# A change to a kernel

A Trainium2 kernel in Tile for eight cores. Each change is traced through the code before it is run; then its result is given, and at the end why.

## The inputs

From the reference program:

~~~python
D_MODEL = 1024
BATCH = 1
SEQ = 2048
DEPTH = 1
HEAD_DIM = 64
A_HEADS = D_MODEL // 128
B_HEADS = D_MODEL // 256
C_HEADS = D_MODEL // 256
A_DIM = A_HEADS * HEAD_DIM
B_DIM = B_HEADS * HEAD_DIM
C_DIM = C_HEADS * HEAD_DIM
D_MIX = A_DIM + B_DIM + C_DIM
IN_SPLITS = (A_DIM, A_DIM, A_DIM, A_HEADS, 2 * B_DIM, B_DIM, B_HEADS, B_HEADS, B_DIM, C_DIM, C_DIM, C_DIM, C_DIM)
IN_WIDTH = 3 * A_DIM + A_HEADS + 4 * B_DIM + 2 * B_HEADS + 4 * C_DIM
Q_BLOCK = 128
MLSTM_CHUNK = 64
HGRN_CHUNK = 16
MLSTM_CONV = 4
FFN_CONV = 3
D_FF = ((8 * D_MODEL // 3 + 255) // 256) * 256
EPS = 1e-6
kernel_name = "hymba_fox_mlstm_hgrn2_trunk"
_drawn_inputs = setup_float32
def setup_float32(seed: int = 0) -> dict:
    key = jax.random.key(0)
    ks = jax.random.split(key, 16)
    f32 = jnp.float32
    nrm = lambda k, shape, s: jax.random.normal(k, shape, f32) * s
    gate_offsets = jnp.concatenate([
        jnp.zeros((3 * A_DIM,), f32), jnp.linspace(1.0, 4.0, A_HEADS, dtype=f32),
        jnp.zeros((3 * B_DIM + B_HEADS,), f32), jnp.linspace(3.0, 6.0, B_HEADS, dtype=f32),
        jnp.zeros((B_DIM + 4 * C_DIM,), f32)])
    return {
        "x": nrm(ks[0], (BATCH, SEQ, D_MODEL), 1.0),
        "lb_logits": nrm(ks[1], (DEPTH, C_DIM), 0.5),
        "norm_mix_g": 1.0 + nrm(ks[2], (DEPTH, D_MODEL), 0.02),
        "w_in": nrm(ks[3], (DEPTH, D_MODEL, IN_WIDTH), D_MODEL ** -0.5),
        "b_in": nrm(ks[4], (DEPTH, IN_WIDTH), 0.02) + gate_offsets,
        "a_q_g": 1.0 + nrm(ks[5], (DEPTH, HEAD_DIM), 0.02),
        "a_k_g": 1.0 + nrm(ks[6], (DEPTH, HEAD_DIM), 0.02),
        "b_conv_w": nrm(ks[7], (DEPTH, MLSTM_CONV, 2 * B_DIM), MLSTM_CONV ** -0.5),
        "out_g": 1.0 + nrm(ks[8], (DEPTH, D_MIX), 0.02),
        "w_out": nrm(ks[9], (DEPTH, D_MIX, D_MODEL), D_MIX ** -0.5),
        "norm_ffn_g": 1.0 + nrm(ks[10], (DEPTH, D_MODEL), 0.02),
        "w_up": nrm(ks[11], (DEPTH, D_MODEL, 2 * D_FF), D_MODEL ** -0.5),
        "ffn_conv_w": nrm(ks[12], (DEPTH, FFN_CONV, 2 * D_FF), FFN_CONV ** -0.5),
        "ffn_conv_b": nrm(ks[13], (DEPTH, 2 * D_FF), 0.02),
        "w_down": nrm(ks[14], (DEPTH, D_FF, D_MODEL), D_FF ** -0.5),
    }
def setup_float32(seed=0):
    import zlib
    import numpy as np
    out = dict(_drawn_inputs(seed))
    spreads = {}
    factors = {'a_q_g': 5.271, 'a_k_g': 5.204, 'out_g': 4.353, 'norm_ffn_g': 4.767, 'ffn_conv_b': 4.729}
    for name, (base, spread) in spreads.items():
        noise = np.random.default_rng([zlib.crc32(name.encode()), seed]).standard_normal(out[name].shape)
        drawn = base * np.exp(spread * noise) if base else spread * noise
        out[name] = __import__('jax').numpy.asarray(drawn.astype(out[name].dtype))
    for name, factor in factors.items():
        out[name] = (out[name] * factor).astype(out[name].dtype)
    return out
def setup_inputs():
    return {k: jnp.asarray(v).astype(jnp.bfloat16) for k, v in setup_float32(0).items()}
~~~

## The kernel

This version passes the check below. Parts that the changes do not touch are left out, as marked.

~~~python
import concourse.bass as bass
import concourse.tile as tile
from concourse import mybir
from concourse.kernels.custom_comms.mesh import (
    tile_mesh_allgather_device,
    tile_mesh_alltoall_device,
)
BF = mybir.dt.bfloat16
HF = mybir.dt.float16
F32 = mybir.dt.float32
ALU = mybir.AluOpType
ACTF = mybir.ActivationFunctionType
AX = mybir.AxisListType
# ... lines 14 to 19 left out
def kernel(tc, ins, outs):
    nc = tc.nc
    V, S, G, T, SY = nc.vector, nc.scalar, nc.gpsimd, nc.tensor, nc.sync
# ... lines 23 to 26 left out
    with (
        tc.tile_pool(name="wbig", bufs=1) as wp,
        tc.tile_pool(name="cst", bufs=1) as cp,
        tc.tile_pool(name="per", bufs=1) as ap,
        tc.tile_pool(name="psB", bufs=2, space=bass.MemoryType.PSUM) as pB,
        tc.tile_pool(name="psC", bufs=1, space=bass.MemoryType.PSUM) as pC,
    ):
        pA_cm = tc.tile_pool(name="psA", bufs=2, space=bass.MemoryType.PSUM)
        pA = pA_cm.__enter__()
        rot_cm = tc.tile_pool(name="rot", bufs=2)
        rp = rot_cm.__enter__()
        att_cm = tc.tile_pool(name="att", bufs=1, side="right")
        tp = att_cm.__enter__()
# ... lines 40 to 46 left out
        def psB(dt=F32):
            n = 512 if dt == F32 else 1024
            t = pB.tile([128, n], dt, name="psb", tag="psb")
            return t
        def psC(tag):
            return pC.tile([128, 512], F32, name="psc" + tag, tag="psc" + tag)
        def act(out_, in_, f, **k):
            return S.activation(out_, in_, f, **k)
        def stt(out_, in0, sc, in1, op0, op1):
            return V.scalar_tensor_tensor(out=out_, in0=in0, scalar=sc, in1=in1, op0=op0, op1=op1)
        def ts(out_, in0, s1, s2, op0, op1=ALU.bypass, eng=None):
            return (eng or V).tensor_scalar(out=out_, in0=in0, scalar1=s1, scalar2=s2, op0=op0, op1=op1)
        def tt(out_, a, b, op, eng=None):
            return (eng or V).tensor_tensor(out=out_, in0=a, in1=b, op=op)
        def mm(o, l, r, start, stop):
            return T.matmul(o, l, r, start=start, stop=stop, skip_group_check=True)
# ... lines 63 to 73 left out
        S.dma_start(out=rowsA[0:8, :].rearrange("h (u d) -> h u d", u=2),
                    in_=b_in[0, 0:1024].rearrange("(u h d) -> h u d", u=2, h=8))
        S.dma_start(out=rowsA[8:16, :], in_=rowsof(ins["norm_mix_g"], 0, 1024))
        wA = wp.tile([128, 28800], BF, name="wA", tag="wA")
# ... lines 78 to 117 left out
        ident = cp.tile([128, 128], BF, name="ident")
        G.memset(ident[:], 0.0)
        G.affine_select(out=ident[:], in_=ident[:], compare_op=ALU.not_equal, fill=1.0, base=0,
                        pattern=[[-1, 128]], channel_multiplier=1)
        identf = cp.tile([128, 128], F32, name="identf")
        G.memset(identf[:], 0.0)
        G.affine_select(out=identf[:], in_=identf[:], compare_op=ALU.not_equal, fill=1.0, base=0,
                        pattern=[[-1, 128]], channel_multiplier=1)
# ... lines 126 to 133 left out
        epst = cp.tile([128, 1], F32, name="epst")
# ... lines 135 to 137 left out
        G.affine_select(out=mQK[:], in_=mQK[:], compare_op=ALU.is_ge, fill=NEG, base=0,
                        pattern=[[-1, 128]], channel_multiplier=1)
        mKQ = cp.tile([128, 128], BF, name="mKQ")
        G.memset(mKQ[:], 0.0)
        G.affine_select(out=mKQ[:], in_=mKQ[:], compare_op=ALU.is_ge, fill=NEG, base=0,
                        pattern=[[1, 128]], channel_multiplier=-1)
        triu = cp.tile([128, 128], F32, name="triu")
        G.affine_select(out=triu[:], in_=onesf[:], compare_op=ALU.is_ge, fill=0.0, base=0,
                        pattern=[[1, 128]], channel_multiplier=-1)
        tbl = cp.tile([128, 8, 8], F32, name="tbl")
        G.affine_select(out=tbl[:], in_=onesf[:, 0:64].rearrange("p (a b) -> p a b", a=8),
                        compare_op=ALU.is_gt, fill=0.0, base=0,
                        pattern=[[1, 8], [-1, 8]], channel_multiplier=0)
        mrow = cp.tile([128, 8], F32, name="mrow")
# ... lines 152 to 179 left out
        def tnorm(src, n, gcol, dst, pool, hook=None):
# ... lines 181 to 184 left out
            ps = psC("b")
# ... lines 186 to 213 left out
        for hp in range(4):
            ps = psA()
# ... lines 216 to 226 left out
            for j in range(2):
                h = hp * 2 + j
                stt(sndh[:, h, 0:256], ps[:, j * 512:j * 512 + 256], cv[:, h:h + 1], rs[:, j * 256:(j + 1) * 256],
                    ALU.add, ALU.mult)
        def logsig(o_, xin, shape, nm):
            a = rp.tile(shape, F32, name=nm + "a")
            m = rp.tile(shape, F32, name=nm + "m")
            act(a[:], xin, ACTF.Abs)
            act(a[:], a[:], ACTF.Exp, scale=-1.0)
            act(a[:], a[:], ACTF.Ln, bias=1.0)
            ts(m[:], xin, 0.0, None, ALU.min)
            tt(o_, m[:], a[:], ALU.subtract)
        zf = tp.tile([128, 2, 8], F32, name="zf")
        for rt in range(2):
            psv = psA()
            ps, pf = psv[:, 0:512], psv[:, 512:1024]
            for k in range(8):
                mm(ps, hT[:, k, 3 + rt * 128:131 + rt * 128], wg[1][:, k, 0:512], k == 0, k == 7)
            for k in range(8):
                mm(pf[:, 0:8], hT[:, k, 3 + rt * 128:131 + rt * 128], wg[1][:, k, 512:520], k == 0, k == 7)
            tt(snd[:, :, 256 + rt * 64:320 + rt * 64], ps.rearrange("p (h d) -> p h d", h=8),
               biasN[:, 0:512].rearrange("p (h d) -> p h d", h=8), ALU.add)
            tt(zf[:, rt, :], pf[:, 0:8], biasN[:, 512:520], ALU.add)
        lfa = tp.tile([128, 2, 8], F32, name="lfa")
        logsig(lfa.rearrange("p a b -> p (a b)"), zf[:].rearrange("p a b -> p (a b)"), [128, 16], "lga")
        V.tensor_copy(snd32[:, :, 192:194], lfa.rearrange("p t h -> p h t"))
        rcv32 = tp.tile([128, 8, 194], F32, name="rcv")
        rcv = rcv32[:].bitcast(BF)
        rcvh = rcv32[:].bitcast(HF)
        tile_mesh_alltoall_device(tc, rcv32[:], snd32[:], "R P S F -> S P R F", replica_groups=GROUPS)
        p0_cm.__exit__(None, None, None)
        bc_cm = tc.tile_pool(name="bc", bufs=1, reuse_waits="tile")
        bp = bc_cm.__enter__()
# ... lines 260 to 264 left out
        for li, m in enumerate(LV):
            cb = bp.tile([128, 128], BF, name=f"cb{m}", tag="cb", bufs=2)
            pat = [[-m, 128 // m], [0, m]] if m > 1 else [[-1, 128]]
            patn = [[m, 128 // m], [0, m]] if m > 1 else [[1, 128]]
            i_ = G.affine_select(out=cb[:], in_=ones[:], compare_op=ALU.is_ge, fill=0.0, base=0,
                            pattern=pat, channel_multiplier=1)
            tc.keep_in_program_order(i_)
            G.affine_select(out=cb[:], in_=cb[:], compare_op=ALU.is_ge, fill=0.0, base=m - 1,
                            pattern=patn, channel_multiplier=-1)
            tt(lmask[:, li, :], cbp[:], cb[:], ALU.subtract, eng=G)
            G.affine_select(out=lmask[:, li, :], in_=lmask[:, li, :], compare_op=ALU.is_gt, fill=0.0, base=0,
# ... lines 276 to 278 left out
        pQ_cm = tc.tile_pool(name="psQ", bufs=2, space=bass.MemoryType.PSUM, reuse_waits="tile")
        pQ = pQ_cm.__enter__()
        def psQ(tag):
            return pQ.tile([128, 512], F32, name="psq" + tag, tag="psq" + tag)
        gw = cp.tile([128, 8, 36], BF, name="gw")
        G.memset(gw[:], 0.0)
        G.tensor_copy(gw[:, :, 0:4], wg[2][:, :, 768:772])
        G.tensor_copy(gw[:, :, 32:36], wg[2][:, :, 772:776])
        zb = bp.tile([128, 4, 259], HF, name="zb")
        for j in range(4):
            ps = psB()
            for k in range(8):
                mm(ps[:, 0:259], wg[2][:, k, j * 128:(j + 1) * 128], hT[:, k, 0:259], k == 0, k == 7)
            act(zb[:, j, :], ps[:, 0:259], ACTF.Identity, bias=cv[:, 8 + j:9 + j])
        ts(zb[:, :, 0:3], zb[:, :, 0:3], flag, None, ALU.mult)
        pg = psB()
# ... lines 295 to 298 left out
        ts(giT[:], pg[0:4, 0:256], cv[0:4, 49:50], None, ALU.add)
        ts(gfT[:], pg[32:36, 0:256], cv[32:36, 49:50], None, ALU.add)
        dgw = bp.tile([128, 4, 4, 128], BF, name="dgw", tag="t4")
        for j in (2, 3, 0, 1):
            for tap in range(4):
                ts(dgw[:, j, tap, :], ident[:], cv[:, 32 + tap * 4 + j:33 + tap * 4 + j], None, ALU.mult, eng=G)
        qa = [tp.tile([128, 512], HF, name=f"qa{t}") for t in range(4)]
        ka = [tp.tile([128, 512], HF, name=f"ka{t}") for t in range(4)]
        va = tp.tile([128, 16, 65], BF, name="va")
        G.memset(va[:, :, 64:65], 1.0)
        V.tensor_copy(va[:, :, 0:64].rearrange("p (r t) d -> p r t d", t=2),
                      rcv[:, :, 256:384].rearrange("p r (t d) -> p r t d", t=2))
        lf = tp.tile([128, 16], F32, name="lf")
        ts(lf[:].rearrange("p (r t) -> p r t", t=2), rcv32[:, :, 192:194], 1.0 / 16, None, ALU.mult)
        pc_ = psQ("2")
        mm(pc_[:, 0:16], triu[:], lf[:], True, True)
        mm(pc_[:, 16:32], onesf[:], lf[:], True, True)
        tot = tp.tile([128, 17], F32, name="tot")
        V.memset(tot[:, 0:1], 0.0)
        totc = tp.tile([128, 16], F32, name="totc")
        V.tensor_copy(totc[:], pc_[:, 16:32])
        V.tensor_tensor_scan(out=tot[:, 1:17], data0=onesf[:, 0:16], data1=totc[:], initial=0.0,
                             op0=ALU.mult, op1=ALU.add)
        negc = tp.tile([128, 16], F32, name="negc")
        stt(negc[:], pc_[:, 0:16], -1.0, tot[:, 0:16], ALU.mult, ALU.subtract)
        csp = tp.tile([128, 16, 3], HF, name="csp")
        for i in range(3):
            V.tensor_copy(csp[:, :, i], negc[:])
            if i < 2:
                tt(negc[:], negc[:], csp[:, :, i], ALU.subtract)
        for t in range(4):
            V.memset(qa[t][64:128, :], 0.0)
            V.memset(ka[t][64:128, :], 0.0)
            V.memset(qa[t][96:99, :], 16.0)
            V.memset(ka[t][64:66, :], 16.0)
            r0, c0 = 4 * (t % 2), 128 * (t // 2)
            ts(qa[t][0:64, :].rearrange("p (r c) -> p r c", r=4), rcvh[0:64, r0:r0 + 4, c0:c0 + 128],
               cv[0:64, 48:49], 0.125, ALU.mult, ALU.mult)
            ts(ka[t][0:64, :].rearrange("p (r c) -> p r c", r=2), rcvh[64:128, 2 * t:2 * t + 2, 0:256],
               cv[64:128, 48:49], None, ALU.mult)
            pr = psQ("1")
            for b in range(4):
                mm(pr[96:99, b * 128:(b + 1) * 128], csp[:, t * 4 + b, :], ident[:], True, True)
            S.copy(ka[t][96:99, :], pr[96:99, 0:512])
        tc.no_sync_barrier()
        nmx = tp.tile([128, 16, 4], F32, name="nmx")
        V.memset(nmx[:], -NEG)
        mhl = tp.tile([128, 16, 2], HF, name="mhl")
        nm = tp.tile([128, 16], F32, name="nm")
        ys = [tp.tile([64, 8, 128], BF, name=f"ys{p}") for p in range(2)]
# ... lines 349 to 353 left out
        def rowmax(t):
            for b in range(4):
                L = (block(t, b) + 1) * 128
                for c in range(0, L, 512):
                    w = min(512, L - c)
                    diag = c + w == L
                    ps = psQ("1")
                    mm(ps[:, 0:w], qa[t][:, b * 128:(b + 1) * 128], ka[c // 512][:, 0:w], True, not diag)
                    if diag:
                        mm(ps[:, w - 128:w], ident[:], mQK[:], False, True)
                    V.tensor_reduce(out=nmx[:, t * 4 + b, c // 512:c // 512 + 1], in_=ps[:, 0:w], axis=AX.X,
                                    op=ALU.max, negate=True)
                    yield
            ib = slice(t * 4, t * 4 + 4)
            V.tensor_reduce(out=nm[:, ib], in_=nmx[:, ib, :], axis=AX.X, op=ALU.min)
            ts(nm[:, ib], nm[:, ib], 1.0 / 16, None, ALU.mult)
            V.tensor_copy(mhl[:, ib, 0], nm[:, ib])
            tt(mhl[:, ib, 1], nm[:, ib], mhl[:, ib, 0], ALU.subtract)
# ... lines 372 to 390 stand in the diff
            so = tp.tile([65, 512], BF, name="so")
            act(so[:], po[0:65, :], ACTF.Square, scale=sc65[:])
            pss = psQ("2")
            mm(pss[0:64, :], ones[0:65, 0:64], so[:], True, True)
            ry = tp.tile([64, 512], F32, name="ry")
            act(ry[:], pss[0:64, :], ACTF.Ln)
            act(ry[:], ry[:], ACTF.Exp, scale=-0.5)
            r0 = 4 * (t % 2)
            stt(ys[t // 2][:, r0:r0 + 4, :], po[0:64, :].rearrange("p (r c) -> p r c", r=4), cv[0:64, 50:51],
                ry[:].rearrange("p (r c) -> p r c", r=4), ALU.mult, ALU.mult)
        def merge(*gens):
            gens = list(gens)
            while gens:
                for g_ in list(gens):
                    if next(g_, "end") == "end":
                        gens.remove(g_)
        yTa = [ap.tile([128, 4, 128], BF, name=f"yTa{p}") for p in range(2)]
        def send_y(p):
            with tc.collective(replica_groups=GROUPS, shared_outs=[yTa[p][:]], sems=1, stream=f"y{p}") as cc:
                (recv,) = cc.sems
                inc = cc.remote_dma_broadcast_einops(yTa[p][:], ys[p][:], remote_sem=recv,
                                                     rearrange="R (c p) S f -> S (R p) c f", sizes={"c": 4, "p": 16})
                cc.wait_inc(recv, inc, acquire=[yTa[p][:]])
        merge(rowmax(0))
        v1 = bp.tile([128, 2, 4, 65], BF, name="v1")
        G.memset(v1[:, :, :, 64:65], 1.0)
        vC = bp.tile([128, 2, 256], BF, name="vC")
        zo = bp.tile([128, 2, 512], BF, name="zo")
        for rt in range(2):
            hs = slice(3 + rt * 128, 131 + rt * 128)
            ps = psB()
            for k in range(8):
                mm(ps[:, 0:256], hT[:, k, hs], wg[2][:, k, 512:768], k == 0, k == 7)
            for k in range(8):
                mm(ps[:, 256:512], hT[:, k, hs], wg[2][:, k, 776:1032], k == 0, k == 7)
            tt(v1[:, rt, :, 0:64], ps[:, 0:256].rearrange("p (h d) -> p h d", h=4),
               biasN[:, 520:776].rearrange("p (h d) -> p h d", h=4), ALU.add)
            tt(zo[:, rt, 0:256], ps[:, 256:512], biasN[:, 776:1032], ALU.add)
            ps2 = psB()
            for k in range(8):
                mm(ps2[:], hT[:, k, hs], wg[3][:, k, 512:1024], k == 0, k == 7)
            tt(vC[:, rt, :], ps2[:, 0:256], biasN[:, 1032:1288], ALU.add)
            tt(zo[:, rt, 256:512], ps2[:, 256:512], biasN[:, 1288:1544], ALU.add)
        xf = bp.tile([128, 1040], F32, name="xf", tag="prX")
# ... lines 435 to 438 left out
        for j in range(2):
            ps = psB()
            for k in range(8):
                mm(ps[:, 0:256], wg[3][:, k, j * 128:(j + 1) * 128], hT[:, k, 3:259], k == 0, k == 7)
            act(xq[:, j, :], ps[:, 0:256], ACTF.Identity, bias=cv[:, 12 + j:13 + j])
            ps = psB()
            for k in range(8):
                mm(ps[:, 0:256], wg[3][:, k, 256 + j * 128:384 + j * 128], hT[:, k, 3:259], k == 0, k == 7)
            b_ = cv[:, 14 + j:15 + j]
            act(fa[:, j, :], ps[:, 0:256], ACTF.Abs, bias=b_)
            ts(fmn[:, j, :], ps[:, 0:256], b_, 0.0, ALU.add, ALU.min)
            ts(fmx[:, j, :], ps[:, 0:256], b_, 0.0, ALU.add, ALU.max)
        wu1 = wp.tile([128, NU1, 2, 8, 256], BF, name="wu1", tag="wA")
        wusrc = ins["w_up"][0].rearrange("(k p) (u j c) -> p u k j c", p=128, u=2, c=256)
        def load_up(dst, d0, j0, j1):
            for j in range(j0, j1):
                for u in range(2):
                    SY.dma_start(out=dst[:, d0 + j - j0, u], in_=wusrc[:, u, :, j, :])
        load_up(wu1, 0, 0, NU1)
        def silu(o_, xin, n, nm):
            e = rp.tile([128, n], F32, name=nm + "e", tag="f2k" if n <= 512 else "f4k", bufs=4 if n <= 512 else 1)
            act(e[:], xin, ACTF.Exp, scale=-1.0)
            act(e[:], e[:], ACTF.Ln, bias=1.0)
            act(e[:], e[:], ACTF.Exp, scale=-1.0)
# ... lines 463 to 466 left out
        sgv = sg[:].rearrange("p (t c) -> p t c", t=2)
        tt(sgv[:, :, 256:512], sgv[:, :, 256:512], zo[:, :, 256:512], ALU.mult, eng=G)
        for rt in range(2):
            tt(sgv[:, rt, :], sgv[:, rt, :], outgN[:], ALU.mult, eng=G)
        qkB = bp.tile([128, 4, 256], BF, name="qkB")
        def conv_qk(p):
            pcv_ = psB()
            for q in range(2):
                j = 2 * p + q
                for tap in range(4):
                    mm(pcv_[:, q * 256:q * 256 + 256], dgw[:, j, tap, :], zb[:, j, tap:tap + 256], tap == 0, tap == 3)
            silu(qkB[:, 2 * p:2 * p + 2, :].rearrange("p a b -> p (a b)"), pcv_[:], 512, "qk")
        conv_qk(1)
# ... lines 480 to 484 left out
        V.tensor_tensor_scan(out=FT[:], data0=onesf[0:4, 0:1].to_broadcast([4, 256]), data1=lfB[:], initial=0.0,
                             op0=ALU.mult, op1=ALU.add)
        tt(gT[0:4, :], giT[:], FT[:], ALU.subtract)
        GT = bp.tile([4, 256], F32, name="GT")
        V.tensor_tensor_scan(out=GT[:], data0=gT[0:4, :], data1=gT[0:4, :], initial=NEG,
# ... lines 490 to 492 left out
        gN = bp.tile([128, 2, 68], F32, name="gN")
        pq = psB()
        for rt in range(2):
            T.transpose(pq[:, rt * 128:rt * 128 + 128], gT[:, rt * 128:(rt + 1) * 128], identf[:])
        V.tensor_copy(gN[:], pq[:, 0:256].rearrange("p (t c) -> p t c", t=2)[:, :, 0:68])
        DG = bp.tile([4, 8], F32, name="DG")
        ts(DG[:, 0:4], identf[0:4, 0:4], GT[:, 255:256], None, ALU.mult)
        ts(DG[:, 4:8], identf[0:4, 0:4], FT[:, 255:256], None, ALU.mult)
        pbc = psB()
# ... lines 502 to 509 left out
        pk = psB(BF)
        for rt in range(2):
            for ti in range(2):
                T.transpose(pk[:, rt * 256 + ti * 128:rt * 256 + ti * 128 + 128],
                            qkB[:, 2 + ti, rt * 128:(rt + 1) * 128], ident[:])
        S.copy(kNB[:], pk[:, 0:512].rearrange("p (t c) -> p t c", t=2))
        wS = bp.tile([128, 2, 4], F32, name="wS")
        tt(wS[:], gN[:, :, 0:4], scl[:, 0:4].unsqueeze(1).to_broadcast([128, 2, 4]), ALU.subtract)
        act(wS[:], wS[:], ACTF.Exp)
        vw = bp.tile([128, 2, 4, 65], BF, name="vw")
        for rt in range(2):
            stt(vw[:, rt], v1[:, rt], 0.125, wS[:, rt, :].unsqueeze(2).to_broadcast([128, 4, 65]), ALU.mult, ALU.mult)
        pU = psB()
        for h in range(4):
            qs = slice(64 * (h % 2), 64 * (h % 2) + 64)
            ti = h // 2
            for rt in range(2):
                mm(pU[qs, ti * 65:ti * 65 + 65], kNB[:, rt, h * 64:(h + 1) * 64], vw[:, rt, h, :], rt == 0, rt == 1)
        V.tensor_copy(pay[:, 0:130], pU[:, 0:130])
        act(fa, fa, ACTF.Exp, scale=-1.0)
        act(fa, fa, ACTF.Ln, bias=1.0)
        tt(fmn[:], fmn[:], fa, ALU.subtract)
        tt(fmx[:], fmx[:], fa, ALU.add)
        kC = bp.tile([128, 2, 256], BF, name="kC")
        act(kC[:], fmx[:], ACTF.Exp, scale=-1.0)
# ... lines 535 to 537 left out
        for j in range(2):
            V.tensor_tensor_scan(out=Bc[:, j, :], data0=onesf[:, 0:1].to_broadcast([128, 256]), data1=fmn[:, j, :],
                                 initial=0.0, op0=ALU.mult, op1=ALU.add)
        V.tensor_copy(pay32[:, 137:139], Bc[:, :, 255:256].rearrange("p a b -> p (a b)"))
        EK = rp.tile([128, 512], BF, name="El", tag="b1k", bufs=4)
        for j in range(2):
            act(EK[:, j * 256:(j + 1) * 256], Bc[:, j, :], ACTF.Exp, scale=-1.0, bias=Bc[:, j, 255:256])
# ... lines 545 to 547 left out
        pk2 = psB(BF)
        for rt in range(2):
            for ti in range(2):
                T.transpose(pk2[:, rt * 256 + ti * 128:rt * 256 + ti * 128 + 128],
                            kd[:, ti, rt * 128:(rt + 1) * 128], ident[:])
        S.copy(kNC[:], pk2[:, 0:512].rearrange("p (t c) -> p t c", t=2))
        pS = psB()
        for h in range(4):
            qs = slice(64 * (h % 2), 64 * (h % 2) + 64)
            ti = h // 2
            for rt in range(2):
                mm(pS[qs, ti * 64:ti * 64 + 64], kNC[:, rt, h * 64:(h + 1) * 64], vC[:, rt, h * 64:(h + 1) * 64],
                   rt == 0, rt == 1)
        V.tensor_copy(pay[:, 130:258], pS[:, 0:128])
        AGr32 = tp.tile([128, 8, 140], F32, name="AGr", tag="snd")
        AGr = AGr32[:].bitcast(BF)
        tile_mesh_allgather_device(tc, AGr32[:], pay32[:], "R P F -> S P R F", replica_groups=GROUPS,
                                   stream="st")
        rst = bp.tile([128, 4, 8], F32, name="rst")
        shf = bp.tile([128, 4, 8], F32, name="shf")
        V.memset(rst[:], 1.0)
        V.memset(rst[:, :, 0:1], 0.0)
        V.memset(shf[:], 0.0)
        yTb = ap.tile([128, 4, 256], BF, name="yTb")
        def side():
            pcn = psC("b")
            for li in range(9):
                m = 256 >> (li + 1) if li < 8 else 0
                R = rp.tile([128, 2, 256], BF, name="Rl", tag="b1k", bufs=4)
                if li < 8:
                    npr = 512 // (2 * m)
                    Bv = Bc[:].rearrange("p a b -> p (a b)").rearrange("p (n u m) -> p n u m", u=2, m=m)
                    Dl = rp.tile([128, 512], F32, name="Dl", tag="f2k", bufs=4)
                    Dv2 = Dl[:].rearrange("p (n w) -> p n w", w=2 * m)
                    Dv = Dl[:].rearrange("p (n u m) -> p n u m", u=2, m=m)
                    tt(Dv2, Bc[:].rearrange("p a b -> p (a b)").rearrange("p (n w) -> p n w", w=2 * m),
                       Bv[:, :, 0, m - 1:m].to_broadcast([128, npr, 2 * m]), ALU.subtract, eng=G)
                    E = rp.tile([128, 512], BF, name="El", tag="b1k", bufs=4)
                    Ev = E[:].rearrange("p (n u m) -> p n u m", u=2, m=m)
                    act(Ev[:, :, 0, :], Dv[:, :, 0, :], ACTF.Exp, scale=-1.0)
                    act(Ev[:, :, 1, :], Dv[:, :, 1, :], ACTF.Exp)
# ... lines 589 to 593 left out
                yield
                rts = [1] if li == 0 else [0, 1]
                pv_ = [psB(), psB()]
                Ac = rp.tile([128, 2, 512], BF, name="Ac", tag="Ac", bufs=2)
                for u in range(2):
                    qs = slice(64 * u, 64 * u + 64)
                    for rt in rts:
                        rs_ = slice(rt * 128, rt * 128 + 128)
                        ls_ = slice(0, 128) if li == 0 else rs_
# ... lines 603 to 606 left out
                yield
                for u in range(2):
                    msk = None if li == 0 else lmask[:, li - 1:li, :].to_broadcast([128, 4, 128])
                    av = Ac[:, u, :].rearrange("p (g t) -> p g t", g=4)
                    if li == 0:
                        S.copy(Ac[:, u, 256:512], pv_[u][:, 256:512])
                    elif u == 0:
                        tt(av, pv_[u].rearrange("p (g t) -> p g t", g=4), msk, ALU.mult)
                    else:
                        Au = rp.tile([128, 512], BF, name="Au", bufs=2)
                        S.copy(Au[:], pv_[u][:])
                        tt(av, Au[:].rearrange("p (g t) -> p g t", g=4), msk, ALU.mult)
                yield
                for rt in rts:
                    lt = 0 if li == 0 else rt
                    for h in range(4):
                        ao = rt * 256 + (h // 2) * 128
                        mm(pcn[:, rt * 256 + h * 64:rt * 256 + 64 + h * 64], Ac[:, h % 2, ao:ao + 128],
                           vC[:, lt, h * 64:(h + 1) * 64], li == 0 and h == 0, False)
            EB = rp.tile([128, 512], BF, name="El", tag="b1k", bufs=4)
# ... lines 627 to 632 stand in the diff
            ts(sp[:], GT[:], -1.0, None, ALU.mult)
            for base in (0, 32, 64):
                V.tensor_copy(Ng[base:base + 4, :], sp[:])
                if base < 64:
                    tt(sp[:], sp[:], Ng[base:base + 4, :], ALU.subtract)
            sel = bp.tile([96, 4, 128], BF, name="sel")
            selc = bp.tile([96, 4], F32, name="selc")
# ... lines 640 to 646 stand in the diff
                qs = slice(64 * (h % 2), 64 * (h % 2) + 64)
                ti = h // 2
                pl = psB()
                for st, co, t0, n in ((0, 0, 0, 256), (1, 256, 128, 128)):
                    o_ = pl[:, co:co + n]
                    mm(o_, sel[:, h, :], Ng[:, t0:t0 + n], st == 0, False)
                    mm(pl[:, co:co + 128], ident[:], mKQ[:], False, True)
                D = rp.tile([128, 384], BF, name="D", tag="b1k", bufs=4)
                act(D[:, 0:256], pl[:, 0:256], ACTF.Exp, bias=gN[:, 0, h:h + 1])
                act(D[:, 256:384], pl[:, 256:384], ACTF.Exp, bias=gN[:, 1, h:h + 1])
                yield
                psx = psB()
                for st, co, t0, n in ((0, 0, 0, 256), (1, 256, 128, 128)):
                    mm(psx[:, co:co + n], qkB[qs, 2 + ti, st * 128:(st + 1) * 128], qkB[qs, ti, t0:t0 + n], True, True)
                A = rp.tile([128, 384], BF, name="Am", tag="Am", bufs=4)
                Am.append(A)
                stt(A[:], psx[:, 0:384], 0.125, D[:], ALU.mult, ALU.mult)
                yield
            for rt in range(2):
                pnum = psB()
                for h in range(4):
                    o_ = pnum[:, h * 65:h * 65 + 65]
                    if rt == 0:
                        mm(o_, Am[h][:, 0:128], v1[:, 0, h, :], True, True)
                    else:
                        mm(o_, Am[h][:, 128:256], v1[:, 0, h, :], True, False)
                        mm(o_, Am[h][:, 256:384], v1[:, 1, h, :], False, True)
# ... lines 674 to 772 stand in the diff
                for h in range(4):
                    mm(pi[:, h * 65:h * 65 + 65], qkB[:, h // 2, rs_], Cpz[:, h, :], True, True)
                n1 = rp.tile([128, 4, 65], F32, name="n1", tag="f2k", bufs=4)
                n2 = rp.tile([128, 4, 65], F32, name="n2", tag="f2k", bufs=4)
                tt(n1[:], numB[:, rt], a1[:, rt, :].unsqueeze(2).to_broadcast([128, 4, 65]), ALU.mult)
                tt(n2[:], pi[:, 0:260].rearrange("p (h d) -> p h d", h=4),
                   a2[:, rt, :].unsqueeze(2).to_broadcast([128, 4, 65]), ALU.mult)
                tt(n1[:], n1[:], n2[:], ALU.add)
                yield
                dn = rp.tile([128, 4], F32, name="dn")
                act(dn[:], n1[:, :, 64], ACTF.Abs)
                tt(dn[:], dn[:], thr[:, rt, :], ALU.max)
                V.reciprocal(dn[:], dn[:])
                tt(obc[:, rt, 0:256].rearrange("p (h d) -> p h d", h=4), n1[:, :, 0:64],
                   dn[:].unsqueeze(2).to_broadcast([128, 4, 64]), ALU.mult)
# ... lines 788 to 806 stand in the diff
                for g_ in list(gens):
                    if next(g_, "end") == "end":
                        gens.remove(g_)
                yield
        def chain(*gens):
            for g_ in gens:
                yield from g_
        def attention():
            yield from zipped(rowmax(1), probs(0))
            yield from zipped(chain(rowmax(2), rowmax(3)), probs(1))
            send_y(0)
# ... lines 818 to 824 stand in the diff
        fp = fp_cm.__enter__()
        wu2 = fp.tile([128, 11 - NU1, 2, 8, 256], BF, name="wu2")
        load_up(wu2, 0, NU1, 11)
        x1 = fp.tile([128, 8, 256], BF, name="x1")
        h2 = ap.tile([128, 8, 256], HF, name="h2", tag="hT")
        def out_proj(p, tiles):
            cs = slice(p * 128, p * 128 + 128)
            for ki in range(8):
                kk = ki if p == 0 else (ki + 4) % 8
                for c in range(8):
                    r_ = yTa[p][:, kk, :] if kk < 4 else yTb[:, kk - 4, cs]
                    mm(tiles[c // 4][:, (c % 4) * 128:(c % 4) * 128 + 128], wo[:, kk, c * 128:(c + 1) * 128], r_,
                       ki == 0 and c % 4 == 0, ki == 7)
            for c4 in range(2):
                tt(x1[:, c4 * 4:c4 * 4 + 4, cs], tiles[c4].rearrange("p (c n) -> p c n", c=4),
                   xT[:, c4 * 4:c4 * 4 + 4, 3 + p * 128:131 + p * 128], ALU.add)
            tnorm(x1[:, :, cs], 128, 24, h2[:, :, cs], fp)
# ... lines 842 to 844 left out
        def up_mm(j, pj, cs):
            for u in range(2):
                for k in range(8):
                    js = slice((j % 2) * 128, (j % 2) * 128 + 128)
                    wt = wu1[:, j // 2, u, k, js] if j // 2 < NU1 else wu2[:, j // 2 - NU1, u, k, js]
                    mm(pj[:, u, :], wt, h2[:, k, cs], k == 0, k == 7)
        def conv(j, pj, n, a):
            for u in range(2):
                jj = j + 22 * u
                pu = pj[:, u, :]
                act(a[:, u, 0:n], pu, ACTF.Identity, scale=cw[:, 2, jj:jj + 1], bias=cw[:, 3, jj:jj + 1])
                stt(a[:, u, 1:n], pu[:, 0:n - 1], cw[:, 1, jj:jj + 1], a[:, u, 1:n], ALU.mult, ALU.add)
                stt(a[:, u, 2:n], pu[:, 0:n - 2], cw[:, 0, jj:jj + 1], a[:, u, 2:n], ALU.mult, ALU.add)
        def glu(j, a, c0, n):
            sl = fp.tile([128, 256], BF, name="slg", bufs=2)
            act(sl[:, 2:n], a[:, 0, 2:n], ACTF.Silu)
            tt(ga[:, j, c0 + 2:c0 + n], sl[:, 2:n], a[:, 1, 2:n], ALU.mult, eng=G)
        pv2 = psC("b")[:].bitcast(BF)
        T.transpose(pv2[:, 0:88], rows2[:], ident[0:88, 0:88])
        T.transpose(pv2[:, 128:216], rows3[:], ident[0:88, 0:88])
        V.tensor_copy(cw[:, 0:2, :].rearrange("p a b -> p (a b)"), pv2[:, 0:88])
        V.tensor_copy(cw[:, 2:4, :].rearrange("p a b -> p (a b)"), pv2[:, 128:216])
        out_proj(0, [psB(), psB()])
        att_cm.__exit__(None, None, None)
        fq_cm = tc.tile_pool(name="ffn2", bufs=1, side="right", reuse_waits="tile")
# ... lines 870 to 874 left out
        out_proj(1, [psQ("2"), psQ("2")])
        tc.keep_in_program_order(S.preload_act_table_set("silu_and_others"))
        pQ_cm.__exit__(None, None, None)
        pF_cm = tc.tile_pool(name="psF", bufs=4, space=bass.MemoryType.PSUM, reuse_waits="tile")
        pF = pF_cm.__enter__()
        for j in range(22):
            ps = pF.tile([128, 512], F32, name="psu", tag="psu")
            pj = ps.rearrange("p (u c) -> p u c", u=2)
            a = fp.tile([128, 2, 256], F32, name="cva", bufs=3)
            up_mm(j, pj, slice(0, 256))
            S.copy(uh[:, j], pj[:, :, 254:256])
            conv(j, pj, 256, a)
            G.tensor_copy(pcv[:, j], a[:, :, 0:2])
            glu(j, a, 0, 256)
        def patch(prev, nj):
            pt_ = fp.tile([128, 2, 22], F32, name="pt_")
            w1v = cw[:, 1, :].rearrange("p (u j) -> p u j", u=2)[:, :, 0:nj]
            w0v = cw[:, 0, :].rearrange("p (u j) -> p u j", u=2)[:, :, 0:nj]
            for col, pc_i, wv in ((0, 1, w1v), (0, 0, w0v), (1, 1, w0v)):
                tt(pt_[:, :, 0:nj], prev(pc_i), wv, ALU.mult)
                pv_ = pcv[:, 0:nj, :, col].rearrange("p j u -> p u j")
                tt(pv_, pv_, pt_[:, :, 0:nj], ALU.add)
            slp = fp.tile([128, 22, 2], F32, name="slp")
            act(slp[:, 0:nj], pcv[:, 0:nj, 0, :], ACTF.Silu)
            tt(ga[:, 0:nj, 0:2], slp[:, 0:nj], pcv[:, 0:nj, 1, :], ALU.mult)
        uhr = fp.tile([128, 8, 88], F32, name="uhr", tag="sq")
        tile_mesh_allgather_device(tc, uhr[:], uh[:].rearrange("p j u c -> p (j u c)"), "R P F -> S P R F",
                                   replica_groups=GROUPS, stream="ha")
        up_ = fp.tile([128, 2, 2, 22], F32, name="up_")
        ts(up_[:].rearrange("p c u j -> p j u c"),
# ... lines 905 to 910 left out
        for pi_, (rt, c0, w) in enumerate(((1, 0, 512), (1, 512, 512), (0, 0, 512), (0, 512, 256), (0, 768, 256))):
            ps = psB()
            for j in range(22):
                mm(ps[:, 0:w], ga[:, j, rt * 128:(rt + 1) * 128], wd[:, j, c0:c0 + w], j == 0, False)
            for k in range(w // 128):
                mm(ps[:, k * 128:(k + 1) * 128], x1[:, c0 // 128 + k, rt * 128:128 + rt * 128], ident[:], False, True)
            fo_ = fo[:, rt * 2 + c0 // 512, c0 % 512:c0 % 512 + w]
            S.copy(fo_, ps[:, 0:w])
            fa_ = fall[:, rt * 2 + c0 // 512, :, c0 % 512:c0 % 512 + w]
            tile_mesh_allgather_device(tc, fa_, fo_, "R P F -> S P R F", replica_groups=GROUPS,
# ... lines 921 to 925 left out
~~~

## The check

Each version is built for the chip and then run in the instruction-level simulator with its race detector on. The run must end, and the outputs must be finite and agree with the reference within bounds. A version can fail by a data race, a semaphore race, a deadlock, NaN or inf, wrong values, a read of memory that it has not written, or a refusal by the build. The simulator fills memory that was never written with NaN and refuses most reads of bytes that still belong to an earlier tile. Tile gives a tile its slot at its first write; tiles of one tag take their slots in the order in which the code first writes them, while other ready work may be reordered; a deadlock over slots is found when the kernel is built.

## Change 1, to the kernel above

~~~diff
--- before.py
+++ after.py
@@ -372,19 +372,28 @@
             pr = psQ("1")
             for b in range(4):
                 mm(pr[64:66, b * 128:(b + 1) * 128], mhl[:, t * 4 + b, :], ident[:], True, True)
-            V.tensor_copy(qa[t][64:66, :], pr[64:66, :])
+            if t:
+                S.copy(qa[t][64:66, :], pr[64:66, :])
+            else:
+                V.tensor_copy(qa[t][64:66, :], pr[64:66, :])
         def probs(t):
             po = psC("a")
             nj = block(t, 3) + 1
-            for j in range(nj):
+            def qk(j):
                 b0 = min(b for b in range(4) if block(t, b) >= j)
                 off = b0 * 128
                 dg = block(t, b0) == j
-                ps = psQ("2")
-                P = tp.tile([128, 512], BF, name="P", bufs=4)
+                ps = psQ("2" if t < 2 or j % 2 else "1")
                 mm(ps[:, off:512], ka[j // 4][:, (j % 4) * 128:(j % 4) * 128 + 128], qa[t][:, off:512], True, not dg)
                 if dg:
                     mm(ps[:, off:off + 128], ident[:], mKQ[:], False, True)
+                return ps, off
+            nxt = qk(0)
+            for j in range(nj):
+                ps, off = nxt
+                if j + 1 < nj:
+                    nxt = qk(j + 1)
+                P = tp.tile([128, 512], BF, name="P", bufs=4)
                 act(P[:, off:512], ps[:, off:512], ACTF.Exp)
                 mm(po[0:65, off:512], va[:, j, :], P[:, off:512], j == 0, j == nj - 1)
                 yield
@@ -627,6 +636,117 @@
             act(EB[:], Bc[:].rearrange("p a b -> p (a b)"), ACTF.Exp)
             qt = bp.tile([128, 2, 256], BF, name="qt")
             tt(qt[:].rearrange("p a b -> p (a b)"), EB[:], qC[:].rearrange("p a b -> p (a b)"), ALU.mult)
+            conv_qk(0)
+            yield
+            sc8 = bp.tile([128, 8, 8], F32, name="sc8")
+            V.tensor_copy(sc8[:], AGr32[:, :, 129:137])
+            V.tensor_copy(shf[:, :, 1:8], AGr32[:, 0:7, 133:137].rearrange("p r h -> p h r"))
+            Ax = bp.tile([128, 4, 8], F32, name="Ax")
+            V.tensor_tensor_scan(out=Ax[:].rearrange("p h r -> p (h r)"), data0=rst[:].rearrange("p h r -> p (h r)"),
+                                 data1=shf[:].rearrange("p h r -> p (h r)"), initial=0.0, op0=ALU.mult, op1=ALU.add)
+            Pm = bp.tile([128, 8, 4], F32, name="Pm")
+            tt(Pm[:], sc8[:, :, 0:4], Ax[:].rearrange("p h r -> p r h"), ALU.subtract)
+            mneg = bp.tile([128, 8], F32, name="mneg")
+            ts(mneg[:], mrow[:], 1.0, 1e30, ALU.subtract, ALU.mult)
+            mb = mrow[:].unsqueeze(2).to_broadcast([128, 8, 4])
+            tt(Pm[:], Pm[:], mb, ALU.mult)
+            tt(Pm[:], Pm[:], mneg[:].unsqueeze(2).to_broadcast([128, 8, 4]), ALU.add)
+            Gp = bp.tile([128, 4], F32, name="Gp")
+            V.tensor_reduce(out=Gp[:], in_=Pm[:].rearrange("p r h -> p h r"), axis=AX.X, op=ALU.max)
+            wB = bp.tile([128, 8, 4], F32, name="wB")
+            tt(wB[:], Pm[:], Gp[:].unsqueeze(1).to_broadcast([128, 8, 4]), ALU.subtract)
+            act(wB[:], wB[:], ACTF.Exp)
+            tt(wB[:], wB[:], mb, ALU.mult)
+            Aow = bp.tile([128, 4], F32, name="Aow")
+            tmp4 = bp.tile([128, 8, 4], F32, name="tmp4")
+            tt(tmp4[:], sc8[:, :, 4:8], mb, ALU.mult)
+            V.tensor_reduce(out=Aow[:], in_=tmp4[:].rearrange("p r h -> p h r"), axis=AX.X, op=ALU.add)
+            tt(Gp[:], Gp[:], Aow[:], ALU.add)
+            yield
+            wsl = bp.tile([128, 8, 2], F32, name="wsl")
+            wBv = wB[:].rearrange("p r (t u) -> p r t u", u=2)
+            V.tensor_copy(wsl[0:64], wBv[0:64, :, :, 0])
+            V.tensor_copy(wsl[64:128], wBv[64:128, :, :, 1])
+            prB = bp.tile([128, 8, 130], F32, name="prB", tag="prX")
+            for ti in range(2):
+                tt(prB[:, :, ti * 65:ti * 65 + 65], AGr[:, :, ti * 65:ti * 65 + 65],
+                   wsl[:, :, ti:ti + 1].to_broadcast([128, 8, 65]), ALU.mult, eng=G)
+            CpF = bp.tile([128, 130], F32, name="CpF")
+            V.tensor_reduce(out=CpF[:], in_=prB[:].rearrange("p r c -> p c r"), axis=AX.X, op=ALU.add)
+            def pad_copy(dst, src, w):
+                V.memset(dst[:], 0.0)
+                for u in range(2):
+                    us = slice(64 * u, 64 * u + 64)
+                    V.tensor_copy(dst[us].rearrange("p (t u) d -> p t u d", u=2)[:, :, u, :],
+                                  src[us, :].rearrange("p (t d) -> p t d", d=w))
+            Cpz = bp.tile([128, 4, 65], BF, name="Cpz")
+            pad_copy(Cpz, CpF[:], 65)
+            yield
+            bt = bp.tile([128, 2, 8], F32, name="bt")
+            tt(bt[:], AGr32[:, :, 137:139].rearrange("p r t -> p t r"), mrow[:].unsqueeze(1).to_broadcast([128, 2, 8]),
+               ALU.mult)
+            bi = bp.tile([128, 2, 8], F32, name="bi")
+            V.tensor_tensor_scan(out=bi[:].rearrange("p t r -> p (t r)"),
+                                 data0=rst[:, 0:2, :].rearrange("p h r -> p (h r)"),
+                                 data1=bt[:].rearrange("p t r -> p (t r)"), initial=0.0, op0=ALU.mult, op1=ALU.add)
+            sx = bp.tile([128, 2, 8], F32, name="sx")
+            tt(sx[:], bi[:, :, 7:8].to_broadcast([128, 2, 8]), bi[:], ALU.subtract)
+            act(sx[:], sx[:], ACTF.Exp)
+            tt(sx[:], sx[:], mrow[:].unsqueeze(1).to_broadcast([128, 2, 8]), ALU.mult)
+            prC = bp.tile([128, 8, 130], F32, name="prC", tag="prX")
+            for ti in range(2):
+                tt(prC[:, :, ti * 64:ti * 64 + 64], AGr[:, :, 130 + ti * 64:194 + ti * 64],
+                   sx[:, ti, :].unsqueeze(2).to_broadcast([128, 8, 64]), ALU.mult, eng=G)
+            SpF = bp.tile([128, 128], F32, name="SpF")
+            V.tensor_reduce(out=SpF[:], in_=prC[:, :, 0:128].rearrange("p r c -> p c r"), axis=AX.X, op=ALU.add)
+            Spz = bp.tile([128, 4, 64], BF, name="Spz")
+            pad_copy(Spz, SpF[:], 64)
+            yield
+            GN, FN = gN[:, :, 32:36], gN[:, :, 64:68]
+            gpb = Gp[:].unsqueeze(1).to_broadcast([128, 2, 4])
+            Gt = bp.tile([128, 2, 4], F32, name="Gt")
+            tt(Gt[:], GN, gpb, ALU.max)
+            a1 = bp.tile([128, 2, 4], F32, name="a1")
+            tt(a1[:], GN, Gt[:], ALU.subtract)
+            act(a1[:], a1[:], ACTF.Exp)
+            a2 = bp.tile([128, 2, 4], F32, name="a2")
+            tt(a2[:], gpb, Gt[:], ALU.subtract)
+            act(a2[:], a2[:], ACTF.Exp)
+            thr = bp.tile([128, 2, 4], F32, name="thr")
+            tt(thr[:], FN, Gt[:], ALU.add)
+            act(thr[:], thr[:], ACTF.Exp, scale=-1.0)
+            yield
+            yBC = bp.tile([128, 2, 512], BF, name="yBC")
+            obc = bp.tile([128, 2, 512], F32, name="obc", tag="t4")
+            rn = bp.tile([128, 2, 8], F32, name="rn")
+            def norm_gate(part, src):
+                ps_ = slice(part * 256, part * 256 + 256)
+                hs_ = slice(part * 4, part * 4 + 4)
+                ssq = rp.tile([128, 2, 256], F32, name="ssq", tag="f2k", bufs=4)
+                act(ssq[:], src, ACTF.Square)
+                V.tensor_reduce(out=rn[:, :, hs_], in_=ssq[:].rearrange("p t (h d) -> p t h d", h=4), axis=AX.X, op=ALU.add)
+                act(rn[:, :, hs_], rn[:, :, hs_], ACTF.Ln, scale=1.0 / 64, bias=epst[:])
+                act(rn[:, :, hs_], rn[:, :, hs_], ACTF.Exp, scale=-0.5)
+                for rt in range(2):
+                    tt(obc[:, rt, ps_].rearrange("p (h d) -> p h d", h=4), src[:, rt].rearrange("p (h d) -> p h d", h=4),
+                       rn[:, rt, hs_].unsqueeze(2).to_broadcast([128, 4, 64]), ALU.mult)
+                    tt(yBC[:, rt, ps_], obc[:, rt, ps_], sgv[:, rt, ps_], ALU.mult)
+            def to_yT(kh):
+                py = psB(BF)
+                for k in range(2):
+                    for rt in range(2):
+                        T.transpose(py[:, k * 256 + rt * 128:k * 256 + rt * 128 + 128],
+                                    yBC[:, rt, kh * 256 + k * 128:kh * 256 + k * 128 + 128], ident[:])
+                S.copy(yTb[:, 2 * kh:2 * kh + 2, :], py[:, 0:512].rearrange("p (k c) -> p k c", k=2))
+            yield
+            for rt in range(2):
+                for h in range(4):
+                    mm(pcn[:, rt * 256 + h * 64:rt * 256 + 64 + h * 64], qt[:, h // 2, rt * 128:rt * 128 + 128], Spz[:, h, :],
+                       False, True)
+            norm_gate(1, pcn.rearrange("p (t c) -> p t c", t=2))
+            yield
+            to_yT(1)
+            yield
             Ng = bp.tile([96, 256], BF, name="Ng")
             sp = rp.tile([4, 256], F32, name="sp", tag="f2k", bufs=4)
             V.memset(Ng[:], 0.0)
@@ -640,7 +760,6 @@
             tt(selc[:], identf[0:96, 0:4], identf[0:96, 32:36], ALU.add)
             tt(selc[:], selc[:], identf[0:96, 64:68], ALU.add)
             V.tensor_copy(sel[:], selc[:].unsqueeze(2).to_broadcast([96, 4, 128]))
-            conv_qk(0)
             numB = bp.tile([128, 2, 4, 65], F32, name="numB")
             Am = []
             for h in range(4):
@@ -674,99 +793,7 @@
                 S.copy(numB[:, rt], pnum[:, 0:260].rearrange("p (h d) -> p h d", h=4))
                 yield
             yield
-            sc8 = bp.tile([128, 8, 8], F32, name="sc8")
-            V.tensor_copy(sc8[:], AGr32[:, :, 129:137])
-            V.tensor_copy(shf[:, :, 1:8], AGr32[:, 0:7, 133:137].rearrange("p r h -> p h r"))
-            Ax = bp.tile([128, 4, 8], F32, name="Ax")
-            V.tensor_tensor_scan(out=Ax[:].rearrange("p h r -> p (h r)"), data0=rst[:].rearrange("p h r -> p (h r)"),
-                                 data1=shf[:].rearrange("p h r -> p (h r)"), initial=0.0, op0=ALU.mult, op1=ALU.add)
-            Pm = bp.tile([128, 8, 4], F32, name="Pm")
-            tt(Pm[:], sc8[:, :, 0:4], Ax[:].rearrange("p h r -> p r h"), ALU.subtract)
-            mneg = bp.tile([128, 8], F32, name="mneg")
-            ts(mneg[:], mrow[:], 1.0, 1e30, ALU.subtract, ALU.mult)
-            mb = mrow[:].unsqueeze(2).to_broadcast([128, 8, 4])
-            tt(Pm[:], Pm[:], mb, ALU.mult)
-            tt(Pm[:], Pm[:], mneg[:].unsqueeze(2).to_broadcast([128, 8, 4]), ALU.add)
-            Gp = bp.tile([128, 4], F32, name="Gp")
-            V.tensor_reduce(out=Gp[:], in_=Pm[:].rearrange("p r h -> p h r"), axis=AX.X, op=ALU.max)
-            wB = bp.tile([128, 8, 4], F32, name="wB")
-            tt(wB[:], Pm[:], Gp[:].unsqueeze(1).to_broadcast([128, 8, 4]), ALU.subtract)
-            act(wB[:], wB[:], ACTF.Exp)
-            tt(wB[:], wB[:], mb, ALU.mult)
-            Aow = bp.tile([128, 4], F32, name="Aow")
-            tmp4 = bp.tile([128, 8, 4], F32, name="tmp4")
-            tt(tmp4[:], sc8[:, :, 4:8], mb, ALU.mult)
-            V.tensor_reduce(out=Aow[:], in_=tmp4[:].rearrange("p r h -> p h r"), axis=AX.X, op=ALU.add)
-            tt(Gp[:], Gp[:], Aow[:], ALU.add)
-            yield
-            wsl = bp.tile([128, 8, 2], F32, name="wsl")
-            wBv = wB[:].rearrange("p r (t u) -> p r t u", u=2)
-            V.tensor_copy(wsl[0:64], wBv[0:64, :, :, 0])
-            V.tensor_copy(wsl[64:128], wBv[64:128, :, :, 1])
-            prB = bp.tile([128, 8, 130], F32, name="prB", tag="prX")
-            for ti in range(2):
-                tt(prB[:, :, ti * 65:ti * 65 + 65], AGr[:, :, ti * 65:ti * 65 + 65],
-                   wsl[:, :, ti:ti + 1].to_broadcast([128, 8, 65]), ALU.mult)
-            CpF = bp.tile([128, 130], F32, name="CpF")
-            V.tensor_reduce(out=CpF[:], in_=prB[:].rearrange("p r c -> p c r"), axis=AX.X, op=ALU.add)
-            def pad_copy(dst, src, w):
-                V.memset(dst[:], 0.0)
-                for u in range(2):
-                    us = slice(64 * u, 64 * u + 64)
-                    V.tensor_copy(dst[us].rearrange("p (t u) d -> p t u d", u=2)[:, :, u, :],
-                                  src[us, :].rearrange("p (t d) -> p t d", d=w))
-            Cpz = bp.tile([128, 4, 65], BF, name="Cpz")
-            pad_copy(Cpz, CpF[:], 65)
-            yield
-            bt = bp.tile([128, 2, 8], F32, name="bt")
-            tt(bt[:], AGr32[:, :, 137:139].rearrange("p r t -> p t r"), mrow[:].unsqueeze(1).to_broadcast([128, 2, 8]),
-               ALU.mult)
-            bi = bp.tile([128, 2, 8], F32, name="bi")
-            V.tensor_tensor_scan(out=bi[:].rearrange("p t r -> p (t r)"),
-                                 data0=rst[:, 0:2, :].rearrange("p h r -> p (h r)"),
-                                 data1=bt[:].rearrange("p t r -> p (t r)"), initial=0.0, op0=ALU.mult, op1=ALU.add)
-            sx = bp.tile([128, 2, 8], F32, name="sx")
-            tt(sx[:], bi[:, :, 7:8].to_broadcast([128, 2, 8]), bi[:], ALU.subtract)
-            act(sx[:], sx[:], ACTF.Exp)
-            tt(sx[:], sx[:], mrow[:].unsqueeze(1).to_broadcast([128, 2, 8]), ALU.mult)
-            prC = bp.tile([128, 8, 130], F32, name="prC", tag="prX")
-            for ti in range(2):
-                tt(prC[:, :, ti * 64:ti * 64 + 64], AGr[:, :, 130 + ti * 64:194 + ti * 64],
-                   sx[:, ti, :].unsqueeze(2).to_broadcast([128, 8, 64]), ALU.mult)
-            SpF = bp.tile([128, 128], F32, name="SpF")
-            V.tensor_reduce(out=SpF[:], in_=prC[:, :, 0:128].rearrange("p r c -> p c r"), axis=AX.X, op=ALU.add)
-            Spz = bp.tile([128, 4, 64], BF, name="Spz")
-            pad_copy(Spz, SpF[:], 64)
-            yield
-            GN, FN = gN[:, :, 32:36], gN[:, :, 64:68]
-            gpb = Gp[:].unsqueeze(1).to_broadcast([128, 2, 4])
-            Gt = bp.tile([128, 2, 4], F32, name="Gt")
-            tt(Gt[:], GN, gpb, ALU.max)
-            a1 = bp.tile([128, 2, 4], F32, name="a1")
-            tt(a1[:], GN, Gt[:], ALU.subtract)
-            act(a1[:], a1[:], ACTF.Exp)
-            a2 = bp.tile([128, 2, 4], F32, name="a2")
-            tt(a2[:], gpb, Gt[:], ALU.subtract)
-            act(a2[:], a2[:], ACTF.Exp)
-            thr = bp.tile([128, 2, 4], F32, name="thr")
-            tt(thr[:], FN, Gt[:], ALU.add)
-            act(thr[:], thr[:], ACTF.Exp, scale=-1.0)
-            yield
-            yBC = bp.tile([128, 2, 512], BF, name="yBC")
-            obc = bp.tile([128, 2, 512], F32, name="obc", tag="t4")
-            rn = bp.tile([128, 2, 8], F32, name="rn")
-            def norm_gate(part, src):
-                ps_ = slice(part * 256, part * 256 + 256)
-                hs_ = slice(part * 4, part * 4 + 4)
-                ssq = rp.tile([128, 2, 256], F32, name="ssq", tag="f2k", bufs=4)
-                act(ssq[:], src, ACTF.Square)
-                V.tensor_reduce(out=rn[:, :, hs_], in_=ssq[:].rearrange("p t (h d) -> p t h d", h=4), axis=AX.X, op=ALU.add)
-                act(rn[:, :, hs_], rn[:, :, hs_], ACTF.Ln, scale=1.0 / 64, bias=epst[:])
-                act(rn[:, :, hs_], rn[:, :, hs_], ACTF.Exp, scale=-0.5)
-                for rt in range(2):
-                    tt(obc[:, rt, ps_].rearrange("p (h d) -> p h d", h=4), src[:, rt].rearrange("p (h d) -> p h d", h=4),
-                       rn[:, rt, hs_].unsqueeze(2).to_broadcast([128, 4, 64]), ALU.mult)
-                    tt(yBC[:, rt, ps_], obc[:, rt, ps_], sgv[:, rt, ps_], ALU.mult)
+            yield
             for rt in range(2):
                 rs_ = slice(rt * 128, rt * 128 + 128)
                 pi = psB()
@@ -788,19 +815,8 @@
             yield
             norm_gate(0, obc[:, :, 0:256])
             yield
-            for rt in range(2):
-                for h in range(4):
-                    mm(pcn[:, rt * 256 + h * 64:rt * 256 + 64 + h * 64], qt[:, h // 2, rt * 128:rt * 128 + 128], Spz[:, h, :],
-                       False, True)
-            norm_gate(1, pcn.rearrange("p (t c) -> p t c", t=2))
-            for kh in range(2):
-                yield
-                py = psB(BF)
-                for k in range(2):
-                    for rt in range(2):
-                        T.transpose(py[:, k * 256 + rt * 128:k * 256 + rt * 128 + 128],
-                                    yBC[:, rt, kh * 256 + k * 128:kh * 256 + k * 128 + 128], ident[:])
-                S.copy(yTb[:, 2 * kh:2 * kh + 2, :], py[:, 0:512].rearrange("p (k c) -> p k c", k=2))
+            yield
+            to_yT(0)
         def zipped(*gens):
             gens = list(gens)
             while gens:
@@ -818,7 +834,14 @@
             yield from probs(2)
             yield from probs(3)
             send_y(1)
-        merge(attention(), side())
+        def weave(main, other, n):
+            live = True
+            while live:
+                for _ in range(n):
+                    live = live and next(main, "end") != "end"
+                next(other, None)
+            merge(other)
+        weave(attention(), side(), 1)
         bc_cm.__exit__(None, None, None)
         rot_cm.__exit__(None, None, None)
         fp_cm = tc.tile_pool(name="ffn", bufs=1, reuse_waits="tile")
~~~

### Trace

1. Hunks in order.
 - rowmax tail: the copy into `qa[t][64:66, :]` goes to ScalarE for t≥1.
 - probs: score matmuls move into `qk(j)`, issued one trip ahead; tag is "2" for t<2, else "2" for odd j and "1" for even j.
 - side: `conv_qk(0)` and the carry blocks (sc8 to thr) move above `Ng`; prB and prC products go to GpSimd; `norm_gate(1)` and new `to_yT(1)` run before the heads; `to_yT(0)` ends.
 - driver: `merge(attention(), side())` becomes `weave(..., 1)`.

2. The ScalarE copy. `S.copy(qa[t][64:66, :], pr[64:66, :])` reads fp32 PSUM and writes fp16 SBUF from partition 64. The PSUM page gives ScalarE reads, and the narrow-write rule concerns PSUM outputs only. The rows were zeroed by `V.memset(qa[t][64:128, :], 0.0)` and read by rowmax matmuls of the same t; Tile tracks those as WAW and WAR. The reader probs(t) is traced after rowmax(t) ends: zipped exhausts rowmax(1) before probs(1), and rowmax(2), rowmax(3) before probs(2). Every row is written before its consumer.

3. Does the lookahead run out of slots in tag "2"? psQ has bufs=2 per tag. For t=0: qk(0) takes slot 0. At j=0, qk(1) takes slot 1, then act reads slot 0 and po(0) follows. At j=1, qk(2) needs slot 0, whose last reader is act(0), traced earlier and dependent only on qk(0). PE order is qk(0), qk(1), po(0), qk(2), po(1). qk(2) waits for act(0), and act(0) waits for nothing behind qk(2). Last trip: no qk, act reads the final tile, then `pss = psQ("2")` takes the other slot, freed by the preceding act. No cycle there.

4. For t=2: qk(0) in "1", qk(1) in "2", qk(2) in "1", and so on. Tag "1" was last used by rowmax(3), whose generator is finished, with `pr` read by ScalarE. Each tag has at most one live score plus a spare. `out_proj(1, [psQ("2"), psQ("2")])` comes after all readers.

5. Are values mixed between trips? `ps, off = nxt` binds trip j's pair before `nxt = qk(j + 1)` rebinds. off is computed inside qk from its own j. Each score has start=True on `off:512`, and the mask matmul accumulates on `off:off+128`, inside columns whose bits the first set. The act and the po matmul read `off:512` only. block's definition is left out, but its use is unchanged. P has 4 slots and is written by act and read by one po matmul. The values match.

6. Names in side after the move. sc8 reads AGr32, gathered before side. Ax reads rst and shf, both memset before side, shf columns 1:8 then filled. Gp, wB, wsl, Cpz, sx, Spz follow in their old relative order. GN and FN come from gN; a1, a2, thr are later read in the rt loop. conv_qk(0) writes qkB 0:2 before the heads read `qkB[qs, ti, ...]`. Ng uses GT and identf. pad_copy is defined before both calls, norm_gate and to_yT before theirs. Nothing moved up depends on numB, Am or Ng.

7. Does obc overwrite dgw, which shares tag "t4" with one slot? dgw's readers are conv_qk(1) and conv_qk(0). conv_qk(0) was moved ahead too: it is traced right after qt, and obc's first write is in norm_gate(1), several yields later. Had conv_qk(0) stayed after the masks, dgw would have been read after obc needed the slot. The moved call line closes it.

8. Tag "prX": xf, prB, prC, one slot. Lines 435 to 438, where xf may be viewed, are left out; among the printed lines that prB now passes (Ng, sel, heads, numB) none names xf, xq, fa, fmn or fmx. prC's write follows the CpF reduce of prB. prC fills columns 0:128 and SpF reads 0:128; prB fills 0:130 and CpF reads 130.

9. GpSimd products. Inputs are AGr (bf16 SBUF) and wsl or sx (fp32 SBUF, broadcast), output fp32 SBUF. The Trainium skill bars GpSimd from PSUM, and none is here. Pool-to-Pool partition hazards do not arise: operands sit on the same partitions and come from DVE or the gather, and DVE reduces the result. Waits across engines come from Tile.

10. Can waiting on the gather earlier on DVE or Pool lock cores together? The gather's input is `pay32`, whose writes (`pay[:, 130:258]` being the last printed) precede side on each core. send_y(0) and send_y(1) may now stand behind such a wait, but no core's gather input depends on a peer's y. No cross-core cycle appears.

11. pcn. li=0, h=0 clears the bank once; columns of rt=0 are first written with bits clear and overwrite. The Spz matmuls add with start False after all nine li trips, then norm_gate(1) reads with ACT and DVE. No pcn write occurs afterwards, so the numerics are unchanged. Reads of one bank by ACT and DVE are serialised by Tile's bank tracking.

12. to_yT indices. to_yT(1) transposes yBC columns 256:384 and 384:512 into yTb 2:4; norm_gate(1) wrote exactly 256:512 for both rt. to_yT(0) reads 0:256 after norm_gate(0) and fills yTb 0:2. All four blocks exist before out_proj. rn halves 0:4 and 4:8 are disjoint, as are obc halves.

13. Rotating tags. psB: py, pl, psx, pnum, pi each have their readers traced before two further psB tiles are needed. f2k (4 slots): ssq, sp and silu's e die in a few lines; n1 and n2 make two. b1k: EB dies at qt, before D. Am still has four live tiles for four slots. No new tile names or sizes are added, so space is unchanged.

14. weave with n=1: one attention step, one side step; an exhausted side returns None; when attention ends, one further side step is made and merge drains the rest. merge on a finished generator removes it at once. Both generators finish before `bc_cm.__exit__`.

15. Weighing: no certain fault was met. The riskiest new access is obc's early write into dgw's slot, closed by the moved `conv_qk(0)`; next is the lookahead score in two slots, closed by act(j) standing ahead of qk(j+2). The remaining doubt lies in xf's unseen views. The forecast is a pass.

Verdict before the run: it passes the check (chance of passing: 88 in 100).

### Result

The version passed the check.

## Why change 1 passed

A near version deadlocked:

~~~text
concourse.bass_interp.DeadlockException: Deadlock detected!
Tile fall_2793 (needed by I-2824, InstRemoteDMABroadcastHostgenTriggerAnt from custom_comms/mesh.py::135) is waiting for a slot of tag 'wA' of pool 'wbig' (bufs=1); all of that tag's slots are held by wu1_831.
Tile pscb_1927 (needed by I-1928, InstMatmult from kernel.py::885) is waiting for a slot of tag 'pscb' (without tag= or offset=, a tile's tag is its name) of pool 'psC' (bufs=1); all of that tag's slots are held by pscb_987.
Tile obc_1565 (needed by I-1583, InstTensorTensor from kernel.py::60) is waiting for a slot of tag 't4' of pool 'bc' (bufs=1); all of that tag's slots are held by dgw_582.
[cut]
~~~

From that version to this one:

~~~diff
--- before.py
+++ after.py
@@ -637,4 +637,6 @@
             qt = bp.tile([128, 2, 256], BF, name="qt")
             tt(qt[:].rearrange("p a b -> p (a b)"), EB[:], qC[:].rearrange("p a b -> p (a b)"), ALU.mult)
+            conv_qk(0)
+            yield
             sc8 = bp.tile([128, 8, 8], F32, name="sc8")
             V.tensor_copy(sc8[:], AGr32[:, :, 129:137])
@@ -759,5 +761,4 @@
             tt(selc[:], selc[:], identf[0:96, 64:68], ALU.add)
             V.tensor_copy(sel[:], selc[:].unsqueeze(2).to_broadcast([96, 4, 128]))
-            conv_qk(0)
             numB = bp.tile([128, 2, 4, 65], F32, name="numB")
             Am = []
~~~

The place most easily broken is the single slot of tag "t4" in pool `bc`. `dgw` and `obc` share it: `dgw = bp.tile([128, 4, 4, 128], BF, name="dgw", tag="t4")` and `obc = bp.tile([128, 2, 512], F32, name="obc", tag="t4")`. obc can take the slot only at its first write, after dgw's last reader. Those readers are `conv_qk(1)`, before `side()`, and `conv_qk(0)`. The change moves obc's first write up, into `norm_gate(1, ...)` ahead of the heads; with `conv_qk(0)` placed right after `qt`, every dgw reader is traced before it.

The near version differs only in that call (and a yield): it stood after `sel`, behind `norm_gate(1)` and `to_yT(1)`. Its message names the pair: `obc_1565 (needed by I-1583, InstTensorTensor ...)` waits for "t4", held by `dgw_582`. The loop closes through the psB tag: tiles of one tag are first written in code order, so the `pcv_` of the late `conv_qk(0)` comes after the `py` of `to_yT(1)`, whose transposes read `yBC`, and yBC needs obc's result. The `fall` and `pscb` lines are later waiters. That the tag has one slot and that dgw still held it comes from the message; a tile's slot is released only after all the tile's accesses.

In the passing kernel before the change, `conv_qk(0)` preceded obc's first write.

On a chip. No chip run of this version is shown, and a pass in the simulator leaves that open.

The trace in hindsight. The forecast was right. Step 7 decided it: it names the tag, both tiles and the moved call, and foretells the near version's fault.

Step 6 slips in one detail: `Ng` is built from `GT` alone, and `identf` feeds `selc`. Nothing turns on it, since both are written before `side()`.

Step 8 rested on left-out lines for xf's views, and step 5 on the left-out `block`; the pass settles that both hold in the simulator. It also settles the early-gather doubt of step 10.

To carry over. When a block that first writes a tile is moved earlier, list every tile sharing its one-slot tag and check that each reader of the earlier tile is still traced before that first write, moving such readers along if needed.
